# A change to a kernel

A Trainium2 kernel in raw Bass. Each change is traced through the code before it is run; then its result is given, and at the end why.

## The inputs

From the reference program:

~~~python
D_MODEL = 1024
BATCH = 1
SEQ = 256
DEPTH = 2
GRID_W = 64
CTX_LEN = 256
N_HEADS = 8
QK_NOPE = 64
QK_ROPE = 32
V_DIM = 64
Q_RANK = 384
KV_RANK = 256
QK_DIM = QK_NOPE + QK_ROPE
ROPE_BASE = 10000.0
Q_BLOCK = 128
CONV_WIDTH = 512
CONV_K = 3
FOURIER_GROUPS = 4
FOURIER_GROUP_CH = 128
FOURIER_WIDTH = FOURIER_GROUPS * FOURIER_GROUP_CH
N_EXPERTS = 32
TOP_K = 4
F_EXPERT = 256
F_SHARED = 256
ROUTED_SCALE = 2.5
N_BRANCHES = 3
EPS = 1e-6
KV_END = KV_RANK + QK_ROPE
Q_END = KV_END + Q_RANK
CB_END = Q_END + CONV_WIDTH
CC_END = CB_END + CONV_WIDTH
CX_END = CC_END + CONV_WIDTH
FOUR_END = CX_END + FOURIER_WIDTH
PROJ_WIDTH = FOUR_END + N_BRANCHES * D_MODEL
kernel_name = "hybrid_mla_conv_fourier_moe_dit"
_drawn_inputs = setup_inputs
def setup_inputs(seed: int = 0) -> dict:
    key = jax.random.key(seed)
    ks = jax.random.split(key, 29)
    f32 = jnp.float32
    def nrm(k, shape, scale):
        return jax.random.normal(k, shape, f32) * scale
    D, L = D_MODEL, DEPTH
    return {
        "x": nrm(ks[0], (BATCH, SEQ, D), 1.0),
        "c": nrm(ks[1], (BATCH, D), 1.0),
        "ctx": nrm(ks[2], (BATCH, CTX_LEN, D), 1.0),
        "c_ctx": nrm(ks[3], (D,), 1.0),
        "w_ada": nrm(ks[4], (L, D, 6 * D), 0.5 * D ** -0.5),
        "b_ada": nrm(ks[5], (L, 6 * D), 0.02),
        "g_pre_mix": 1.0 + nrm(ks[6], (L, D), 0.02),
        "g_post_mix": 1.0 + nrm(ks[7], (L, D), 0.02),
        "g_pre_ffn": 1.0 + nrm(ks[8], (L, D), 0.02),
        "g_post_ffn": 1.0 + nrm(ks[9], (L, D), 0.02),
        "w_in": nrm(ks[10], (L, D, PROJ_WIDTH), D ** -0.5),
        "b_gate": nrm(ks[11], (L, N_BRANCHES * D), 0.02),
        "g_q": 1.0 + nrm(ks[12], (L, Q_RANK), 0.02),
        "w_uq": nrm(ks[13], (L, Q_RANK, N_HEADS * QK_DIM), Q_RANK ** -0.5),
        "g_kv": 1.0 + nrm(ks[14], (L, KV_RANK), 0.02),
        "w_ukv": nrm(ks[15], (L, KV_RANK, N_HEADS * (QK_NOPE + V_DIM)), KV_RANK ** -0.5),
        "w_mla_out": nrm(ks[16], (L, N_HEADS * V_DIM, D), (N_HEADS * V_DIM) ** -0.5),
        "conv_w": nrm(ks[17], (L, CONV_K, CONV_WIDTH), CONV_K ** -0.5),
        "w_conv_out": nrm(ks[18], (L, CONV_WIDTH, D), CONV_WIDTH ** -0.5),
        "w_four_out": nrm(ks[19], (L, FOURIER_WIDTH, D), FOURIER_WIDTH ** -0.5),
        "w_out": nrm(ks[20], (L, D, D), D ** -0.5),
        "w_router": nrm(ks[21], (L, D, N_EXPERTS), D ** -0.5),
        "b_router": nrm(ks[22], (L, N_EXPERTS), 0.01),
        "w_gate_e": nrm(ks[23], (L, N_EXPERTS, D, F_EXPERT), D ** -0.5),
        "w_up_e": nrm(ks[24], (L, N_EXPERTS, D, F_EXPERT), D ** -0.5),
        "w_down_e": nrm(ks[25], (L, N_EXPERTS, F_EXPERT, D), F_EXPERT ** -0.5),
        "w_gate_s": nrm(ks[26], (L, D, F_SHARED), D ** -0.5),
        "w_up_s": nrm(ks[27], (L, D, F_SHARED), D ** -0.5),
        "w_down_s": nrm(ks[28], (L, F_SHARED, D), F_SHARED ** -0.5),
    }
def setup_inputs(seed=0):
    import zlib
    import numpy as np
    out = dict(_drawn_inputs(seed))
    spreads = {}
    factors = {'g_post_ffn': 4.169, 'b_gate': 3.202, 'g_q': 8.0, 'g_kv': 8.0}
    for name, (base, spread) in spreads.items():
        noise = np.random.default_rng([zlib.crc32(name.encode()), seed]).standard_normal(out[name].shape)
        drawn = base * np.exp(spread * noise) if base else spread * noise
        out[name] = __import__('jax').numpy.asarray(drawn.astype(out[name].dtype))
    for name, factor in factors.items():
        out[name] = (out[name] * factor).astype(out[name].dtype)
    return out
~~~

## The kernel

This version passes the check below. Parts that the changes do not touch are left out, as marked.

~~~python
import numpy as np
import concourse.bass as bass
from concourse import mybir
from concourse.alu_op_type import AluOpType as ALU
from contextlib import ExitStack
DM, DEPTH, GRID_W = 1024, 2, 64
H, NOPE, ROPE, VD = 8, 64, 32, 64
QK = NOPE + ROPE
QR, KVR = 384, 256
CONV = 512
FG, FC = 4, 128
NE, TOPK, FE = 32, 4, 256
ROUTED_SCALE, EPS = 2.5, 1e-6
ROPE_BASE = 10000.0
P = 128
KC = DM // P
NTILE = 4
SEQ = 256
# ... lines 19 to 22 left out
BANKS = 8
# ... lines 24 to 43 left out
class Groups:
    def __init__(self):
        self.at, self.count, self.emptied_at = {}, {"act": 0, "dve": 0}, []
        self.shift, self.bank_at = 0, {}
    def add(self, owner, *key):
        self.at[key] = len(self.emptied_at)
        self.bank_at[key] = (len(self.emptied_at) + self.shift) % BANKS
        self.count[owner] += 1
        self.emptied_at.append((owner, self.count[owner]))
# ... lines 53 to 87 left out
def plan():
    g = Groups()
    alternate = lambda k: "act" if k % 2 else "dve"
    for l in range(DEPTH):
        act = ACTIVE[l]
        def add(owner, *key):
            g.add(owner, l, *key)
# ... lines 95 to 100 stand in the diff
                    g.add("dve", "pick", 0)
        if l == 0:
            for k in range(KC):
                if k == 4:
                    g.add("dve", "ada", 3)
# ... lines 106 to 108 left out
        else:
            g.shift = -len(g.emptied_at) % BANKS
# ... lines 111 to 159 left out
        g.add("dve", l, "columns")
        g.add("dve", l, "rank")
        g.add("act", l, "sgu", 0, 0)
        g.add("dve", l, "table")
        g.add("dve", l, "turn")
# ... lines 165 to 173 stand in the diff
    ACT, AX = mybir.ActivationFunctionType, mybir.AxisListType.X
    G = plan()
    ctx = ExitStack()
    def sb(name, shape, dt=f32):
        return ctx.enter_context(nc.sbuf_tensor(name, shape, dt))
    def sb_over(name, shape, first, views):
        with ExitStack() as lent:
            if first:
                lent.enter_context(nc.sbuf_tensor(name + "_skip", [P, first], f32))
            under = [lent.enter_context(nc.sbuf_tensor(n, size, f32r)) for n, size in views]
        return (sb(name, shape), *under)
    def one(name):
        return ctx.enter_context(nc.semaphore(name))
    def by_layer(name):
        return [one(f"{name}_{l}") for l in range(DEPTH)]
    with ctx:
        xres = sb("xres", [P, NTILE, DM])
        hT, h_lo = sb_over("hT", [P, KC, NTILE * P], 0, [("h_lo", [P, KC, NTILE * P])])
# ... lines 192 to 232 left out
        pick_w = placed[:, 0:16].rearrange("p (t k) -> p t k", k=TOPK)
        pos = placed[:, 16:32].rearrange("p (t k) -> p t k", k=TOPK)
# ... lines 235 to 283 left out
        onehot = route[:, 384:896].rearrange("p (t k e) -> p t k e", t=NTILE, k=TOPK)
        tri = qkv[:, 0:256]
        column_of, rank_of = qkv[:, 256:256 + P], qkv[:, 384:384 + P]
        id_of = qkv[:, 704:720].rearrange("p (t k) -> p t k", k=TOPK)
        over = qkv[:, 720:724]
        sooner, is_at = (qkv[:, c:c + 64].rearrange("p (t k j) -> p t k j", t=NTILE, k=TOPK) for c in (728, 808))
        order_of = qkv[:, 792:808].rearrange("p (t k) -> p t k", k=TOPK)
        row_of_item_in = [w.rearrange("p a b -> p (a b)").rearrange("p (n c) -> p n c", c=P) for w in (m_lo[:, 4:8, :], m_lo[:, 2:4, :])]
        id_of_item = oT_lo[:, :, :].rearrange("p a b -> p (a b)").rearrange("p (n c) -> p n c", c=P)
        absent = qkv[:, 512:512 + P]
        oh_tmp = tmp2[:, 0, :].rearrange("p (t k e) -> p t k e", t=NTILE, k=TOPK)
# ... lines 295 to 298 left out
        dn_s = hT[:, 0:4, :].rearrange("p a b -> p (a b)").rearrange("p (k n) -> p k n", k=2)
# ... lines 300 to 308 left out
        xT = [oT_b[:, DM * j:DM * j + DM] for j in range(2)]
        x_hi = [oT_lo[:, 2 * j:2 * j + 2, :].rearrange("p a b -> p (a b)") for j in range(2)]
        x_lo = [h_lo[:, 4 + 2 * j:6 + 2 * j, :].rearrange("p a b -> p (a b)") for j in range(2)]
# ... lines 312 to 315 left out
        aT_e = [head[:, 1024 + 256 * j:1280 + 256 * j] for j in range(2)]
        y_e = [bT[:, 2 * j:2 * j + 2, :].rearrange("p a b -> p (a b)") for j in range(2)]
        y_hi = [bT_lo[:, 2 * j, :] for j in range(2)]
        y_lo = [bT_lo[:, 2 * j + 1, :] for j in range(2)]
        slot_token = [h_lo[:, 4, 256 * j:256 * j + 256] for j in range(2)]
        token_iota = qkv[:, 728:984]
# ... lines 322 to 327 stand in the diff
        ahead_up = early_acc[:, 2048:4096].rearrange("p (k n) -> p k n", k=KC)
        ahead_dn = [w.rearrange("p (k n) -> p k n", k=2) for w in
                    (xres[:, 2:4, :].rearrange("p t d -> p (t d)"), qkv[:, 2048:4096])]
        gu_lo = [ring_lo[:, u, :].rearrange("p (a k n) -> p a k n", a=2, k=KC) for u in range(UNROLL)]
        dn = [w.rearrange("p (k n) -> p k n", k=2) for w in
# ... lines 333 to 344 left out
        y_rows = nc.dram_tensor("y_rows_0", (P * ACTIVE[0] * TOPK, DM), f32, kind="Internal").ap()
        ps = ctx.enter_context(nc.psum_tensor("ps", [P, BANKS * 512], f32))
        psum_full = one("psum_full")
# ... lines 348 to 392 left out
        weights_placed, token_placed, mixed = one("weights_placed"), one("token_placed"), one("mixed")
# ... lines 394 to 396 left out
        xt_act, xt_dve = by_layer("xt_act"), by_layer("xt_dve")
# ... lines 398 to 404 left out
        def wait_full(eng, *key):
            eng.wait_ge(psum_full, G.at[key] + 1)
        def wait_emptied(eng, *key):
            owner, n = G.emptied_at[G.at[key]]
            eng.wait_ge(emptied[owner], n)
# ... lines 410 to 413 left out
        item_at, last_reader, loads, before = {}, [], [], []
# ... lines 415 to 564 left out
        def wait_combined(eng, l, t):
            if t == ON_POOL:
                eng.wait_ge(added_by_pool, 2 * TOPK)
# ... lines 568 to 575 left out
        def _(sp):
# ... lines 577 to 588 left out
            for l in range(DEPTH):
# ... lines 590 to 611 left out
                def load_gate_up(u, b, e, first=False):
                    if not first:
                        sp.wait_ge(gu_full[l], 4 * b + (u - 3 + off))
                    elif l:
                        if b < 0:
                            wait_full(sp, l, "sgu", 1, 1)
# ... lines 618 to 623 left out
                    else:
                        wait_full(sp, l, "sgu", 1, 1)
# ... lines 626 to 663 left out
                wait_emptied(sp, l, "items")
# ... lines 665 to 694 left out
        def _(pool):
# ... lines 696 to 713 left out
            for l in range(DEPTH):
# ... lines 715 to 777 left out
                wait_emptied(pool, l, "items")
# ... lines 779 to 811 left out
                seq = prologue(l)
# ... lines 813 to 822 left out
        def _(act_e):
# ... lines 824 to 838 left out
            for l in range(DEPTH):
                act = ACTIVE[l]
                n_tok = P * act
# ... lines 842 to 901 left out
                for k in range(KC):
                    nc.scalar.activation(h_hi_of[l][:, k, 0:n_tok], hT[:, k, 0:n_tok], ACT.Copy).then_inc(h_hi_ready[l], 1)
                def split_in(i):
                    if i < len(IN_TILES):
                        if i >= 2:
                            wait_full(act_e, l, *IN_TILES[i - 2])
                        nc.scalar.activation(in_hi(i), in_columns(act_e, l, i), ACT.Copy).then_inc(w_hi_ready[l], 1)
                def take_kv(t):
                    wait_full(act_e, l, "kv", t)
                    square(bank(l, "kv", t)[:, 0:KVR], 4 + t, KVR)
                    nc.scalar.activation(kvlat[:, t, :], bank(l, "kv", t)[:, 0:KV_END], ACT.Copy).then_inc(emptied["act"], 1)
                for t in range(act):
                    take_kv(t)
                for t in range(act):
# ... lines 916 to 919 left out
                    nc.scalar.activation(qlat[:, t, :], bank(l, "q", t)[:, 0:QR], ACT.Copy).then_inc(emptied["act"], 1)
# ... lines 921 to 943 left out
                for t in range(NTILE):
                    for j in range(2):
# ... lines 946 to 948 left out
                        nc.scalar.activation(vtok[:, t, 4 * j:4 * j + 4, :], src[:, :, NOPE:], ACT.Copy).then_inc(emptied["act"], 1)
                        take_sums("kvup", t, j)
                n = 0
                for f in range(FG):
                    for s in range(act // 2):
                        wait_full(act_e, l, "four1", f, s)
                        nc.scalar.activation(four_ab[n], bank(l, "four1", f, s), ACT.Copy).then_inc(emptied["act"], 1)
# ... lines 956 to 958 left out
                for kind, u in attention_steps(l):
                    h, s = units[u]
                    if kind == "T":
                        wait_full(act_e, l, "qT", h)
                        nc.scalar.activation(headT[0:QK, h % 2, 0, 0:n_tok], bank(l, "qT", h)[0:QK, 0:n_tok],
                                             ACT.Copy).then_inc(emptied["act"], 1)
# ... lines 965 to 974 left out
                    elif kind == "PT":
                        nk = 4 if s == 0 else 2
                        wait_full(act_e, l, "PT", h, s, 1)
                        nc.scalar.activation(probsT[:, u % 2, 0:nk, P:2 * P],
                                             bank(l, "PT", h, s, 1)[:, 0:P * nk].rearrange("p (k q) -> p k q", q=P),
                                             ACT.Copy).then_inc(emptied["act"], 1)
                    else:
                        take_sums("O", h, s)
                def split_gate(n):
                    if n < 3 * KC:
                        if n >= 2:
                            wait_full(act_e, l, "g", *divmod(n - 2, KC))
                        nc.scalar.activation(w_hi[:, n % 2, :, :], gate_columns(act_e, l, n), ACT.Copy).then_inc(w_hi_ready[l], 1)
# ... lines 988 to 990 left out
                def split_branch(n):
# ... lines 992 to 995 left out
                    nc.scalar.activation(v_hi[:, :, :], w, ACT.Copy).then_inc(v_hi_ready[l], 1)
# ... lines 997 to 1024 left out
                for j in range(2):
                    for k in range(KC):
                        wait_out_weights(act_e, l, j, k)
                        if j == 0:
                            act_e.wait_ge(merged[l], KC + k + 1)
                            nc.scalar.activation(h_hi_of[l][:, k, 0:n_tok], mT_of[l][:, k, 0:n_tok], ACT.Copy).then_inc(h_hi_ready[l], 1)
                        w, high, _ = out_weights(l, j, k)
                        nc.scalar.activation(high, w, ACT.Copy).then_inc(w_hi_ready[l], 1)
                wait_emptied(act_e, l, "y", 2, KC - 1)
                for t in range(act):
                    if t >= 2:
                        act_e.wait_ge(x_updated[l], t - 1)
                    for j in range(2):
                        wait_full(act_e, l, "out", t, j)
                        square(bank(l, "out", t, j), 12 + 2 * t + j, 512)
                        nc.scalar.activation(rows[:, t % 2, 512 * j:512 * j + 512], bank(l, "out", t, j), ACT.Copy)\
# ... lines 1041 to 1047 left out
                nc.scalar.activation(score_T[:, 0:n_tok], bank(l, "rt")[:, 0:n_tok], ACT.Copy).then_inc(emptied["act"], 1)
                for t in range(act):
                    for j in range(2):
                        wait_full(act_e, l, "hrow", t, j)
                        nc.scalar.activation(hrow[t][:, 512 * j:512 * j + 512], bank(l, "hrow", t, j), ACT.Copy)\
# ... lines 1053 to 1058 left out
                act_e.wait_ge(id_ready, NTILE * TOPK * l + 1)
                def split_pairs(u, b, n=None):
                    act_e.wait_ge(gu_loaded[0][u], 32 * b + 32)
                    for j in range(4):
# ... lines 1063 to 1067 left out
                        nc.scalar.activation(pair(e_hi, j), pair(gu[u], j), ACT.Copy).then_inc(e_hi_ready, 1)
                for f in range(2):
                    if l == 0 and f == 1:
                        wait_emptied(act_e, l, "items")
                        split_pairs(0, 0, 0)
                    wait_full(act_e, l, "sgu", f, 0)
                    nc.scalar.activation(silu_s[:, f, 0:n_tok], bank(l, "sgu", f, 0)[:, 0:n_tok], ACT.Silu).then_inc(emptied["act"], 1)
                wait_emptied(act_e, l, "items")
                more = nc.scalar.value_load(more_u[0:1, 0:1], min_val=0, max_val=4)
                half = wide[l] // 2
                fw = CAP[l] * 2
                off = AHEAD[l]
                def take_x(u, b, n=None):
                    act_e.wait_ge(xt_full[l], 4 * b + (u + 1 + off))
                    if n is None or n >= 2:
                        act_e.wait_ge(gu_full[l], 4 * b + (u - 1 + off))
# ... lines 1084 to 1090 stand in the diff
                        act_e.wait_ge(a_ready[l], 4 * b + (u - 1 + off))
                    nc.scalar.activation(silu_e[u % 2][:, 0:fw], ps[:, 512 * (u % 2):512 * (u % 2) + fw], ACT.Silu)\
                        .then_inc(silu_ready[l], 1)
                def take_y(u, b, n=None):
                    act_e.wait_ge(y_full[l], 4 * b + (u + 1 + off))
                    if l:
                        if n is None or n >= 2:
                            act_e.wait_ge(mixed, 4 * b + (u - 1 + off))
                        nc.scalar.activation(y_hi[u % 2], ps[:, Y_AT[1]:Y_AT[1] + 512], ACT.Copy).then_inc(y_act[l], 1)
# ... lines 1100 to 1102 left out
                    nc.scalar.activation(y_e[u % 2][:, 0:512], ps[:, Y_AT[0]:Y_AT[0] + 512], ACT.Copy).then_inc(y_act[l], 1)
                last = more + (BLOCKS - 1)
                if l == 0:
                    for n in range(UNROLL):
                        take_x(n, 0, n)
# ... lines 1108 to 1112 left out
                    with nc.scalar.Fori(1, more + BLOCKS) as b:
                        for u in range(UNROLL):
                            take_x(u, b)
# ... lines 1116 to 1120 left out
                else:
                    seq = prologue(l)
                    for n in range(len(seq)):
                        take_x(*seq[n], n)
                        if n >= 1:
                            silus(*seq[n - 1], n - 1)
                        if n >= 2:
                            take_y(*seq[n - 2], n - 2)
                    with nc.scalar.Fori(1, more + BLOCKS) as b:
                        for u in range(UNROLL):
                            take_x(u, b)
# ... lines 1132 to 1136 left out
                def move_out(t):
                    wait_acc(act_e, 0, t)
                    nc.scalar.activation(acc[:, t, :], acc_of_tile(t), ACT.Copy).then_inc(moved, 1)
# ... lines 1140 to 1163 left out
        def _(pe):
            opened = [0]
            def group(*key):
                n = G.at[key]
                assert n == opened[0]
                opened[0] += 1
                if n >= BANKS:
                    owner, count = G.emptied_at[n - BANKS]
                    pe.wait_ge(emptied[owner], count)
                return bank(*key)
            def arrived(*key):
                return wait_arrived(pe, *key)
            def chain(dst, pairs):
                for n, (a, b) in enumerate(pairs):
                    ins = nc.tensor.matmul(dst, a, b, start=n == 0, stop=n == len(pairs) - 1)
                return ins
            for l in range(DEPTH):
                act = ACTIVE[l]
                n_tok = P * act
                tile = lambda t: slice(P * t, P * t + P)
                def ada(a):
# ... lines 1185 to 1190 left out
                    ins.then_inc(psum_full, 1)
                def pick(a):
# ... lines 1193 to 1199 left out
                    if a % 2:
                        ins.then_inc(psum_full, 1)
                def sum_chunks(*key):
                    for lc, pair in chunks_after(l, *key):
# ... lines 1204 to 1208 left out
                        ins.then_inc(psum_full, 1)
# ... lines 1210 to 1216 left out
                def transpose_late(n, tiles):
# ... lines 1218 to 1227 left out
                    for k in range(KC):
                        cols = xn[:, tiles - 1, :].rearrange("p (q k) -> p k q", k=KC)[:, k, :]
                        nc.tensor.transpose(dst[k][:, tile(tiles - 1)], cols, ident[:, :]).then_inc(psum_full, 1)
                def transpose_h(n, tiles):
                    for k in range(KC):
# ... lines 1233 to 1242 left out
                        ins.then_inc(psum_full, 1)
                if l == 0:
                    pe.wait_ge(consts_loaded, 80)
                def transpose_half(name, t0):
                    pe.wait_ge(xn_ready[l], t0 + 2)
                    for j in range(4):
# ... lines 1249 to 1253 left out
                        ins.then_inc(psum_full, 1)
                def kv(t):
# ... lines 1256 to 1263 left out
                    ins.then_inc(psum_full, 1)
# ... lines 1265 to 1273 left out
                for t in range(act):
                    dst = group(l, "q", t)
                    w = arrived(l, "q")
                    chain(dst[:, 0:QR], [(hT[:, k, tile(t)], w[:, k, :]) for k in range(KC)]).then_inc(psum_full, 1)
# ... lines 1278 to 1280 left out
                for i, (name, f) in enumerate(IN_TILES):
# ... lines 1282 to 1293 left out
                    ins.then_inc(psum_full, 1)
                    sum_chunks(name, f)
                pe.wait_ge(lat_ready, l + 1)
                for c in range(2):
# ... lines 1298 to 1300 left out
                    ins.then_inc(psum_full, 1)
                for c in range(3):
# ... lines 1303 to 1305 left out
                    ins.then_inc(psum_full, 1)
                    sum_chunks("cqT", c)
                for t in range(NTILE):
                    for j in range(2):
# ... lines 1310 to 1312 left out
                        chain(dst, [(ckvT[:, c, tile(t)], w[:, c, 512 * j:512 * j + 512]) for c in range(2)]).then_inc(psum_full, 1)
                        sum_chunks("kvup", t, j)
                for t in range(act):
                    for j in range(2):
# ... lines 1317 to 1319 left out
                        chain(dst[:, 0:4 * QK], [(cqT[:, c, tile(t)], w[:, c, 4 * QK * j:4 * QK * (j + 1)]) for c in range(3)])\
                            .then_inc(psum_full, 1)
                pe.wait_ge(dft_loaded, 16 * (l + 1))
                for f in range(FG):
                    wait_emptied(pe, l, "f", f)
                    for s in range(act // 2):
# ... lines 1326 to 1329 left out
                        ins.then_inc(psum_full, 1)
                        sum_chunks("four1", f, s)
                for f in range(FG):
# ... lines 1333 to 1339 left out
                    ins.then_inc(psum_full, 1)
# ... lines 1341 to 1344 left out
                for kind, u in attention_steps(l):
                    h, s = units[u]
                    nk = 4 if s == 0 else 2
                    if kind == "T":
                        for name, rows_of_head, dim in (("kT", ktok, NTILE), ("qT", qtok, act)):
# ... lines 1350 to 1352 left out
                            ins.then_inc(psum_full, 1)
                    elif kind == "S":
# ... lines 1355 to 1357 left out
                        for t in range(2):
                            dst = group(l, "S", h, s, t)
                            nc.tensor.matmul(dst[:, 0:512 - k0], headT[0:QK, h % 2, 0, tile(2 * s + t)],
                                             headT[0:QK, h % 2, 1, k0:512], start=True, stop=True).then_inc(psum_full, 1)
                    elif kind == "PT":
                        for t in range(2):
# ... lines 1364 to 1367 left out
                            ins.then_inc(psum_full, 1)
                    else:
# ... lines 1370 to 1372 left out
                        for k in range(nk):
                            for i in range(2):
                                ins = nc.tensor.matmul(dst[i][VD * i:VD * i + VD, 0:SEQ], vtok[:, (NTILE - nk) + k, h - 1 + i, :],
                                                       probsT[:, i, k, :], start=k == 0, stop=k == nk - 1, skip_group_check=True)
                                if k == nk - 1:
                                    ins.then_inc(psum_full, 1)
# ... lines 1379 to 1381 left out
                for b in range(3):
                    for dc in range(KC):
# ... lines 1384 to 1391 left out
                        ins.then_inc(psum_full, 1)
# ... lines 1393 to 1401 left out
                        ins.then_inc(psum_full, 1)
                        sum_chunks("y", b, dc)
                for t in range(act):
                    for j in range(2):
# ... lines 1406 to 1416 left out
                        ins.then_inc(psum_full, 1)
                transpose_late(2, act)
                dst = group(l, "rt")
                for k in range(KC):
                    wait_emptied(pe, l, "h", 2, k)
                    g = NE * (k % 4)
                    ins = nc.tensor.matmul(dst[g:g + NE, 0:n_tok], wr[:, k, :], hT[:, k, 0:n_tok], start=k < 4, stop=k >= 4,
                                           skip_group_check=True)
                ins.then_inc(psum_full, 1)
                for t in range(act):
                    for j in range(2):
                        dst = group(l, "hrow", t, j)
                        for k in range(4):
                            ins = nc.tensor.transpose(dst[:, tile(k)], hT[:, 4 * j + k, tile(t)], ident[:, :])
                        ins.then_inc(psum_full, 1)
                    if t == 0:
                        dst = group(l, "score")
# ... lines 1434 to 1436 left out
                        ins.then_inc(psum_full, 1)
                def shared_in(f, a):
                    dst = group(l, "sgu", f, a)
                    pe.wait_ge(shared_loaded, 32 * (l + 1))
                    w = gu[1 if l else 3]
                    chain(dst[:, 0:n_tok], [(w[:, a, k, P * f:P * f + P], hT[:, k, 0:n_tok]) for k in range(KC)]).then_inc(psum_full, 1)
                ones, above = tri[:, 0:P], tri[:, P:2 * P]
                dst = group(l, "columns")
                pe.wait_ge(tri_loaded, 16 * (l + 1))
                nc.tensor.matmul(dst[:, 0:P], ones, above, start=True, stop=True).then_inc(psum_full, 1)
                dst = group(l, "rank")
                pe.wait_ge(mask_ready, l + 1)
                for t in range(act):
                    chain(dst[:, NE * t:NE * t + NE], [(ones, mask[:, a, :]) for a in range(t)] + [(above, mask[:, t, :])])
# ... lines 1451 to 1454 left out
                ins.then_inc(psum_full, 1)
                shared_in(0, 0)
                dst = group(l, "table")
                for n in range(act * TOPK):
                    pe.wait_ge(id_ready, NTILE * TOPK * l + n + 1)
                    ins = nc.tensor.matmul(dst[:, 0:P], id_of_item[:, n, :], row_of_item_in[l][:, n, :], start=n == 0, stop=n == act * TOPK - 1)
                ins.then_inc(psum_full, 1)
                dst = group(l, "turn")
                pe.wait_ge(needed_ready, l + 1)
                nc.tensor.matmul(dst[:, 0:1], above, needed, start=True, stop=True)
                nc.tensor.matmul(dst[:, 1:2], ones, needed, start=True, stop=True).then_inc(psum_full, 1)
                shared_in(0, 1)
                dst = group(l, "items")
                pe.wait_ge(turn_ready, l + 1)
                for a in range(2):
                    ins = nc.tensor.matmul(dst[0:1, MAX_ITEMS * a:MAX_ITEMS * (a + 1)], item_t[:, 2 + a:3 + a], turn,
# ... lines 1471 to 1485 stand in the diff
                def transpose_x(u, b, n=None):
                    pe.wait_ge(x_gathered[l][u], 16 * b + (16 + once_more(l, u)))
                    if n is None or n >= 1:
                        pe.wait_ge(xt_act[l], 4 * b + (u + off))
# ... lines 1490 to 1496 stand in the diff
                    o = 512 * (u % 2)
                    if not narrow:
                        pe.wait_ge(xt_dve[l], 4 * b + u + 1)
                        for k in range(KC):
                            if k % 2 == 0:
                                pe.wait_ge(e_lo_ready, 16 * b + (4 * u + k // 2 + 1))
                            hi, lo = x_hi[u % 2][:, tile(k)], x_lo[u % 2][:, tile(k)]
                            nc.tensor.matmul(ps[:, o:o + 512], hi, e_hi[:, :, k, :], start=k == 0, stop=False)
                            nc.tensor.matmul(ps[:, o:o + 512], hi, gu_lo[u][:, :, k, :], start=False, stop=False)
                            ins = nc.tensor.matmul(ps[:, o:o + 512], lo, e_hi[:, :, k, :], start=False, stop=k == KC - 1)
# ... lines 1507 to 1514 left out
                    pe.wait_ge(xt_act[l], 4 * b + (u + 1 + off))
                    x = xT[u % 2]
                    if early == 1:
                        for a, w in enumerate((ahead_gate, ahead_up)):
                            for k in range(KC):
                                xk = x[:, P * (k % 4) + 64 * (k // 4):P * (k % 4) + 64 * (k // 4) + 64]
                                for f in range(2):
                                    ins = nc.tensor.matmul(ps[64 * f:64 * f + 64, o + P * a:o + P * a + P], xk, w[:, k, P * f:P * f + P],
# ... lines 1523 to 1525 left out
                    for k in range(KC):
                        xk = x[:, P * (k % 4) + 64 * (k // 4):P * (k % 4) + 64 * (k // 4) + 64]
                        for f in range(2):
                            w = (gu_of[l][u] if early is None else gu[3])[:, :, k, P * f:P * f + P]
                            ins = nc.tensor.matmul(ps[64 * f:64 * f + 64, o:o + 256], xk, w, start=k == 0,
                                                   stop=k == KC - 1, skip_group_check=True)
                    ins.then_inc(gu_full[l], 1)
                def transpose_a(u, b, n=None):
# ... lines 1534 to 1539 left out
                    for f in range(1 if narrow else 2):
                        ins = nc.tensor.transpose(ps[:, c + P * f:c + P * f + P], a_e[u % 2][:, tile(f)], ident[:, :])
                    ins.then_inc(at_full[l], 1)
                def down(u, b, n=None):
# ... lines 1544 to 1554 left out
                    for f in range(2):
                        for c in range(2):
                            if not narrow:
                                ins = nc.tensor.matmul(ps[:, Y_AT[0] + 512 * c:Y_AT[0] + 512 * c + 512], aT_e[u % 2][:, tile(f)],
                                                       w[:, f, 512 * c:512 * c + 512], start=f == 0, stop=f == 1)
                            else:
                                ins = nc.tensor.matmul(ps[64 * c:64 * c + 64, Y_AT[1]:Y_AT[1] + 512], aT_e[u % 2][:, 64 * f:64 * f + 64],
# ... lines 1562 to 1578 left out
                            ins.then_inc(mixed, 1)
                def add_shared():
                    pe.wait_ge(sdn_loaded, 32)
                    for t in range(act):
                        for f in range(2):
                            for hf in range(2):
# ... lines 1585 to 1592 stand in the diff
                        gate_up(*seq[n - 1], early=n - 1 if off and n - 1 < EARLIEST else None)
                    if n >= 2 and narrow:
                        transpose_a(*seq[n - 2], n - 2)
                    if n >= 3:
                        mix(*seq[n - 3], n - 3)
                    if n >= 2:
                        down(*seq[n - 2], n - 2)
# ... lines 1600 to 1625 left out
                for t in range(act if l == 0 else 0):
# ... lines 1627 to 1629 left out
                    for hf in range(2):
                        ins = chain(acc_of_tile(t)[:, 512 * hf:512 * hf + 512],
# ... lines 1632 to 1634 left out
        def _(dve):
# ... lines 1636 to 1642 left out
            for l in range(DEPTH):
                act = ACTIVE[l]
                n_tok = P * act
# ... lines 1646 to 1756 left out
                def split_in(i):
                    if i < len(IN_TILES):
                        w = in_columns(dve, l, i)
                        dve.wait_ge(w_hi_ready[l], i + 1)
                        V.tensor_tensor(in_lo(l, i), w, in_hi(i).bitcast(f32), ALU.subtract).then_inc(w_lo_ready[l], 1)
# ... lines 1762 to 1801 left out
                for f in range(4):
# ... lines 1803 to 1816 left out
                    V.tensor_tensor(bT[:, f, 0:n_tok], bT[:, f, 0:n_tok], tmp2[:, f % 2, 0:n_tok], ALU.mult).then_inc(conv_ready[l], 1)
# ... lines 1818 to 1855 left out
                for f in range(FG):
# ... lines 1857 to 1859 left out
                    V.tensor_copy(fT[:, f, 0:n_tok], bank(l, "four2", f)[:, 0:n_tok]).then_inc(emptied["dve"], 1)
# ... lines 1861 to 1904 left out
                def split_branch(n):
# ... lines 1906 to 1908 left out
                    V.tensor_tensor(v_lo[:, :, :], w, v_hi[:, :, :].bitcast(f32), ALU.subtract).then_inc(v_lo_ready[l], 1)
                    if dc == 0:
                        for c in range(4):
                            dve.wait_ge(br_hi_ready[l], 4 * b + c + 1)
                            V.tensor_tensor((oT_lo, bT_lo, fT_lo)[b][:, c, 0:n_tok], (oT, bT, fT)[b][:, c, 0:n_tok],
                                            br_hi[:, c, 0:n_tok].bitcast(f32), ALU.subtract).then_inc(br_lo_ready[l], 1)
# ... lines 1915 to 1938 left out
                for j in range(2):
                    for k in range(KC):
# ... lines 1941 to 1947 left out
                        V.tensor_tensor(low, w, high.bitcast(f32), ALU.subtract).then_inc(w_lo_ready[l], 1)
# ... lines 1949 to 2011 left out
                V.tensor_tensor(row_of_item_in[l][:, 0:n_id, :], column_of.rearrange("p (a c) -> p a c", a=1).to_broadcast([P, n_id, P]),
                                columns.to_broadcast([P, n_id, P]), ALU.is_equal).then_inc(emptied["dve"], 1)
                each = lambda a, t: a[:, t, :].rearrange("p (k a) -> p k a", a=1).to_broadcast([P, TOPK, TOPK])
                all_of = lambda a, t: a[:, t, :].rearrange("p (a k) -> p a k", a=1).to_broadcast([P, TOPK, TOPK])
# ... lines 2016 to 2022 left out
                for n in range(n_id):
                    t, k = divmod(n, TOPK)
# ... lines 2025 to 2038 left out
                if l == 0:
                    for t in range(act):
                        ins = V.tensor_tensor(is_at[:, t], all_of(order_of, t),
                                              iota[:, 0:TOPK].rearrange("p (k a) -> p k a", a=1).to_broadcast([P, TOPK, TOPK]), ALU.is_equal)
# ... lines 2043 to 2053 left out
                def activate_shared(f):
                    wait_full(dve, l, "sgu", f, 1)
                    wait_emptied(dve, l, "sgu", f, 0)
                    V.tensor_tensor(act_s[:, f, 0:n_tok], bank(l, "sgu", f, 1)[:, 0:n_tok], silu_s[:, f, 0:n_tok], ALU.mult)\
                        .then_inc(emptied["dve"], 1)
                activate_shared(0)
                wait_full(dve, l, "items")
                V.tensor_scalar(item_col, bank(l, "items")[0:1, 0:MAX_ITEMS], float(P), None, ALU.add)
                V.tensor_copy(item_expert, bank(l, "items")[0:1, MAX_ITEMS:2 * MAX_ITEMS]).then_inc(emptied["dve"], 1)
                if l:
                    dve.wait_ge(rows_ready, 2)
                    for n in range(n_id):
                        t, k = divmod(n, TOPK)
                        ins = V.tensor_scalar(weight_of_item[:, n, :], rank_of, pos[:, t, k:k + 1], pick_w[:, t, k:k + 1],
                                              ALU.is_equal, ALU.mult)
                    ins.then_inc(weights_placed, 1)
                    V.tensor_scalar(token_of, row_g[l], half_id, 0.5, ALU.subtract, ALU.mult)
                    V.tensor_copy(token_iota[:, 0:P], column_of)
                    V.tensor_scalar(token_iota[:, P:2 * P], column_of, float(P), None, ALU.add)
                    V.tensor_scalar(weight_of[:, P:P + 1], iota[:, 0:1], 0.0, None, ALU.mult)
                def split_pairs(u, b):
# ... lines 2075 to 2094 stand in the diff
                        dve.wait_ge(y_full[l], 4 * b + (u - 1 + off))
                    c = A_AT[l]
                    V.tensor_copy(aT_e[u % 2][:, 0:fw], ps[:, c:c + fw]).then_inc(at_ready[l], 1)
                def activate(u, b, n=None):
                    dve.wait_ge(silu_ready[l], 4 * b + (u + 1 + off))
                    if n is None or n >= 2:
                        dve.wait_ge(at_full[l], 4 * b + (u - 1 + off))
                    o = 512 * (u % 2) + fw
                    if l:
                        at = n if n is not None else V.value_load(item_col[:, bass.ds(4 * b + (u + off), 1)], min_val=0, max_val=P)
                        V.scalar_tensor_tensor(a_e[u % 2][:, 0:fw], ps[:, o:o + fw], weight_of[:, bass.ds(at, 1)], silu_e[u % 2][:, 0:fw],
                                               ALU.mult, ALU.mult).then_inc(a_ready[l], 1)
                        return at
                    V.tensor_tensor(a_e[u % 2][:, 0:fw], ps[:, o:o + fw], silu_e[u % 2][:, 0:fw], ALU.mult).then_inc(a_ready[l], 1)
# ... lines 2109 to 2112 left out
                def take_y(u, b, n=None):
                    if l:
                        dve.wait_ge(y_act[l], 4 * b + (u + 1 + off))
                        V.tensor_tensor(y_lo[u % 2], ps[:, Y_AT[1]:Y_AT[1] + 512], y_hi[u % 2].bitcast(f32), ALU.subtract).then_inc(y_dve[l], 1)
                        return
                    dve.wait_ge(y_full[l], 4 * b + u + 1)
                    if n is None or n >= 2:
                        dve.wait_ge(y_stored[l][(u - 2) % 4], 16 * b + (16 if u >= 2 else 0))
                    V.tensor_copy(y_e[u % 2][:, 512:1024], ps[:, Y_AT[0] + 512:Y_AT[0] + 1024]).then_inc(y_dve[l], 1)
                last = more + (BLOCKS - 1)
                if l == 0:
# ... lines 2124 to 2130 stand in the diff
                            split_pairs(n, 0)
                            activate(n - 1, 0, n - 1)
                    with nc.vector.Fori(1, more + BLOCKS) as b:
                        for u in range(UNROLL):
                            take_aT((u - 2) % 4, b - (u < 2))
                            take_x(u, b)
# ... lines 2137 to 2141 left out
                else:
                    seq = prologue(l)
                    for n in range(len(seq)):
                        if n >= 2:
                            take_aT(*seq[n - 2], n - 2)
                        if n >= 1:
                            activate(*seq[n - 1], n - 1)
                        if n >= 2:
                            take_y(*seq[n - 2], n - 2)
                        if n >= 1:
                            place_tokens(*seq[n - 1], n - 1, n - 1)
# ... lines 2153 to 2166 left out
                def add_rows(t, rs, l=l):
                    for r in rs:
# ... lines 2169 to 2171 left out
                        if r < TOPK - 1:
# ... lines 2173 to 2201 left out
def shape_tables():
# ... lines 2203 to 2211 left out
    seq = (np.stack([np.cos(b), -np.sin(b)]) / np.sqrt(SEQ)).reshape(2, 2, P, SEQ).transpose(2, 0, 1, 3).reshape(P, 1024)
# ... lines 2213 to 2236 left out
    arrays, I, C = {}, {}, {}
    for group, into in (({n: inputs[n] for n in _INS}, I), (shape_tables(), C)):
# ... lines 2239 to 2246 left out
~~~

## The check

Each version is built for the chip and then run in the instruction-level simulator with its race detector on. The run must end, and the outputs must be finite and agree with the reference within bounds. A version can fail by a data race, a semaphore race, a deadlock, NaN or inf, wrong values, a read of memory that it has not written, or a refusal by the build. The simulator fills memory that was never written with NaN and refuses most reads of bytes that still belong to an earlier tile.

## Change 1, to the kernel above

~~~diff
--- before.py
+++ after.py
@@ -95,6 +95,7 @@
             for lc, pair in chunks_after(l, *key):
                 g.add("act", "sum", lc, pair[1])
         if l == 0:
+            g.shift = 4
             for a in range(3):
                 g.add("dve", "ada", a)
                 if a == 1:
@@ -165,9 +166,9 @@
         g.add("dve", l, "sgu", 0, 1)
         g.add("dve", l, "items")
         g.add("act", l, "sgu", 1, 0)
-        g.add("dve", l, "sgu", 1, 1)
         if l:
             g.add("dve", l, "weights")
+        g.add("dve", l, "sgu", 1, 1)
     return g
 def hybrid_layers(nc, I, C, out):
     f32, f32r, u32 = mybir.dt.float32, mybir.dt.float32r, mybir.dt.uint32
@@ -322,6 +323,7 @@
         token_of = head[:, 1536:1537 + P]
         weight_of = head[:, 1665:1666 + P]
         weight_of_item = oT_b[:, 1024:2048].rearrange("p (n c) -> p n c", c=P)
+        x_at = lambda l, n: 1536 if l and n in (0, 1) else X_AT[l]
         X_AT, A_AT, Y_AT = [1024, 1024], [2048, 1536], [3072, 1536]
         gu = [ring[:, u, :].rearrange("p (a k n) -> p a k n", a=2, k=KC) for u in range(UNROLL)]
         ahead_gate = ring[:, 2, 2048:4096].rearrange("p (k n) -> p k n", k=KC)
@@ -1084,7 +1086,7 @@
                     if l == 0:
                         nc.scalar.activation(x_hi[u % 2], ps[:, 1024:2048], ACT.Copy).then_inc(xt_act[l], 1)
                         return
-                    nc.scalar.activation(xT[u % 2][:, 0:512], ps[:, X_AT[1]:X_AT[1] + 512], ACT.Copy).then_inc(xt_act[l], 1)
+                    nc.scalar.activation(xT[u % 2][:, 0:512], ps[:, x_at(1, n):x_at(1, n) + 512], ACT.Copy).then_inc(xt_act[l], 1)
                 def silus(u, b, n=None):
                     act_e.wait_ge(gu_full[l], 4 * b + (u + 1 + off))
                     if n is None or n >= 2:
@@ -1471,15 +1473,8 @@
                                            start=True, stop=True)
                 ins.then_inc(psum_full, 1)
                 shared_in(1, 0)
-                shared_in(1, 1)
-                if l:
-                    dst = group(l, "weights")
-                    pe.wait_ge(weights_placed, 1)
-                    chain(dst[:, 0:P], [(weight_of_item[:, n, :], row_of_item_in[l][:, n, :].bitcast(f32)) for n in range(act * TOPK)])\
-                        .then_inc(psum_full, 1)
-                    wait_emptied(pe, l, "weights")
-                wait_emptied(pe, l, "sgu", 1, 0)
-                wait_emptied(pe, l, "sgu", 1, 1)
+                wait_emptied(pe, l, "sgu", 0, 0)
+                wait_emptied(pe, l, "items")
                 more = nc.tensor.value_load(more_u[0:1, 0:1], min_val=0, max_val=4)
                 narrow = CAP[l] < P
                 off = AHEAD[l]
@@ -1490,7 +1485,7 @@
                         if not narrow:
                             pe.wait_ge(xt_dve[l], 4 * b + u)
                     for k in range(wide[l] // P):
-                        c = X_AT[l] + P * k
+                        c = x_at(l, n) + P * k
                         ins = nc.tensor.transpose(ps[:, c:c + P], xg[u][:, tile(k)], ident[:, :])
                     ins.then_inc(xt_full[l], 1)
                 def gate_up(u, b, early=None):
@@ -1585,8 +1580,28 @@
                                 nc.tensor.matmul(sum_of_tile(t)[:, 512 * hf:512 * hf + 512], act_s[:, f, tile(t)],
                                                  dn_s[:, f, 512 * hf:512 * hf + 512], start=False, stop=f == 1, skip_group_check=True)
                 seq = prologue(l)
+                if l:
+                    dst = group(l, "weights")
+                    pe.wait_ge(weights_placed, 1)
+                    chain(dst[:, 0:P], [(weight_of_item[:, n, :], row_of_item_in[l][:, n, :].bitcast(f32)) for n in range(act * TOPK)])\
+                        .then_inc(psum_full, 1)
+                dst = group(l, "sgu", 1, 1)
+                w = gu[1 if l else 3]
+                late_first = [4, 5, 6, 7, 0, 1, 2, 3]
+                for i, k in enumerate(late_first):
+                    if i == 4:
+                        transpose_x(*seq[0], 0)
+                    ins = nc.tensor.matmul(dst[:, 0:n_tok], w[:, 1, k, P:2 * P], hT[:, k, 0:n_tok], start=i == 0, stop=i == KC - 1)
+                ins.then_inc(psum_full, 1)
                 for n in range(len(seq)):
-                    transpose_x(*seq[n], n)
+                    if n == 1:
+                        wait_emptied(pe, l, "sgu", 1, 0)
+                        if l:
+                            wait_emptied(pe, l, "weights")
+                    if n == 2:
+                        wait_emptied(pe, l, "sgu", 1, 1)
+                    if n >= 1:
+                        transpose_x(*seq[n], n)
                     if n >= 2 and not narrow:
                         transpose_a(*seq[n - 2], n - 2)
                     if n >= 1:
@@ -2075,20 +2090,21 @@
                     for j in range(4):
                         dve.wait_ge(e_hi_ready, 16 * b + (4 * u + j + 1))
                         V.tensor_tensor(pair(gu_lo[u], j), pair(gu[u], j), pair(e_hi, j).bitcast(f32), ALU.subtract).then_inc(e_lo_ready, 1)
+                def take_x(u, b, n=None):
+                    dve.wait_ge(xt_act[l], 4 * b + u + 1)
+                    V.tensor_tensor(x_lo[u % 2], ps[:, 1024:2048], x_hi[u % 2].bitcast(f32), ALU.subtract).then_inc(xt_dve[l], 1)
                 if l == 0:
                     split_pairs(0, 0)
-                activate_shared(1)
-                if l:
+                    take_x(0, 0, 0)
+                else:
                     wait_full(dve, l, "weights")
                     V.tensor_copy(weight_of[:, 0:P], bank(l, "weights")[:, 0:P]).then_inc(emptied["dve"], 1)
                     wait_emptied(dve, l, "weights")
+                activate_shared(1)
                 wait_emptied(dve, l, "items")
                 off = AHEAD[l]
                 more = V.value_load(more_u[0:1, 0:1], min_val=0, max_val=4)
                 fw = CAP[l] * 2
-                def take_x(u, b, n=None):
-                    dve.wait_ge(xt_act[l], 4 * b + u + 1)
-                    V.tensor_tensor(x_lo[u % 2], ps[:, 1024:2048], x_hi[u % 2].bitcast(f32), ALU.subtract).then_inc(xt_dve[l], 1)
                 def take_aT(u, b, n=None):
                     dve.wait_ge(at_full[l], 4 * b + (u + 1 + off))
                     if n is None or n >= 2:
@@ -2124,7 +2140,8 @@
                     for n in range(UNROLL):
                         if n >= 2:
                             take_aT(n - 2, 0, n - 2)
-                        take_x(n, 0, n)
+                        if n >= 1:
+                            take_x(n, 0, n)
                         if n >= 3:
                             take_y(n - 3, 0, n - 3)
                         if n >= 1:
~~~

### Trace

1. The hunks in order.
 - plan: layer 0 starts with `g.shift = 4`, so every layer 0 group moves by four banks.
 - plan: "weights" now precedes `sgu 1,1`.
 - `x_at`: layer 1 prologue tiles 0 and 1 use PSUM column 1536 instead of 1024.
 - ACT `take_x` and PE `transpose_x` use `x_at`.
 - PE: `shared_in(1, 1)`, the weights group and three emptied waits are removed before `more`. Waits on `sgu 0,0` and `items` replace them.
 - PE: weights and `sgu 1,1` reappear after `seq`, with `transpose_x(*seq[0], 0)` inside the second chain. The emptied waits move to n == 1 and n == 2.
 - DVE: `take_x(0, 0, 0)` goes ahead of `activate_shared(1)` in layer 0, the weights copy goes ahead of it in layer 1, and the layer 0 loop skips `take_x` at n = 0.

2. Group order. `group` asserts `n == opened[0]`. The plan's tail is columns, rank, sgu00, table, turn, sgu01, items, sgu10, (weights), sgu11. PE opens sgu10 by `shared_in(1, 0)`, then weights if l, then sgu11, which matches. `psum_full` rises in the same order, since the inserted transposes increment only `xt_full`. DVE empties items, weights, sgu11, matching the owner counts.

3. Shift. `add` stores `(len + shift) % 8`. Within a layer the distance-8 wait still names the same bank. At layer 1 the shift becomes `-len % 8`, so layer 1 begins at bank 0 as before. The set of banks held at the end of layer 0 changes, but the whole expert phase with its own waits lies between the two.

4. Layer 1 banks. Gate/up uses banks 0 and 1, `X_AT[1]` = 1024 is bank 2, and 1536 is bank 3 (also A and Y). The layer's group total is not printed. The new waits and `x_at` are consistent with sgu10 in bank 0, weights in 1, sgu11 in 2, and so sgu00 in 3 and items in 7. On that layout x(0) goes to bank 3, whose last owner sgu00 is waited for. At n = 1, x(1) uses bank 3 after `xt_act >= 1`, and gate_up(0) uses bank 0 after the sgu10 wait. At n = 2, x(2) enters bank 2 after the sgu11 wait, gate_up(1) uses bank 1 freed at n = 1, and `transpose_a(0)` enters bank 3 after `transpose_x(2)` has waited for `xt_act >= 2`. Each reuse has a wait.

5. Do producer and reader of x agree on the column? Both evaluate `x_at` with the prologue's n; in the Fori n is None, and `None in (0, 1)` is false, giving 1024. `X_AT` is bound on the line after the lambda but before any call.

6. Layer 0 banks. x fills 1024:2048, banks 2 and 3, and gate_up(0) bank 0. With sgu11 in bank e and sgu10 in e-1, e-1 must avoid 2 and 3, and e must avoid 0, 2 and 3. The total of layer 0 depends on left-out plan lines and on `chunks_after`. It cannot be formed; no printed line shows a conflict. The shift of 4 has no other visible purpose than to clear this.

7. Can the transpose in the middle of the sgu11 chain spoil its sum? The first matmul has `start=i == 0`, the last `stop=i == KC - 1`. The Trainium skill's PSUM page says that a start flag clears bits only in the output's bank and quadrants. With x in a different bank the partial sum stays.

8. Is hT overwritten while sgu11 reads it? `h_lo` lies over hT, and `x_lo[0] = h_lo[:, 4:6]`. In layer 0 DVE now writes it during the chain. The order is `late_first = [4, 5, 6, 7, 0, 1, 2, 3]`, so chunks 4 to 7 are issued before `transpose_x`. `xt_full` is attached to the last transpose, and the Trainium skill's TensorE page states that matmuls complete in program order. ACT waits for `xt_full >= 1`, DVE for `xt_act >= 1`. Chunks 4 and 5 are therefore finished. Chunks 0 to 3, later `dn_s`, stay intact until sgu11 is full, provided its load keeps such a wait; that load line is left out.

9. Other overlays. `x_hi[0]` is in `oT_lo`, the home of `id_of_item`; its table matmuls precede the transpose on PE. `xT[1]` is `oT_b[:, 1024:2048]`, the home of `weight_of_item`. ACT writes it after `xt_full >= 2`, behind the weights chain on PE. `xT[0]` does not overlap it.

10. Layer 0 liveness. ACT finishes the split and the sgu10 silu, then takes x(0). DVE splits pairs, takes x(0), then waits for sgu11. PE needs only `x_gathered[0][0]` within the chain. Then sgu10 is emptied by ACT, `transpose_x(1)` finds `xt_act >= 1` and `xt_dve >= 1`, and gate_up(0) finds `xt_dve >= 1` and the e_lo counts. At n = 2 DVE has emptied sgu11. The loop then takes x(1), x(2), x(3), so `xt_dve` totals four as before. Whether the pool gather waits on sgu11 is left out; such a wait would close a cycle, but none is printed.

11. Layer 1 liveness. DVE places weights, PE waits `weights_placed >= 1` and fills the group, DVE copies it, then waits for sgu11. PE gives sgu11 after x(0). No printed cycle. `weight_of` still has its own emptied wait before `activate` reads it.

12. Removed waits. Gate_up(0) can now finish before `activate_shared(1)`, so ACT may write `silu_e[0]` while DVE still reads `silu_s[:, 1]`. Would these share bytes? Their allocations are left out. `act_s` must outlive the expert prologue for `add_shared` anyway. This remains an unseen risk. The `more_u` load has the items wait, which ACT and DVE use too.

13. Operands. The interleaved matmuls use the same gu slot, columns `P:2 * P` and hT operands as `shared_in(1, 1)`. PE order keeps the read of `gu[1]` or `gu[3]` before sgu11 full, on which the printed SP loads wait.

14. Weighing. No printed line yields a certain fault. The riskiest new access is the DVE write of `x_lo[0]` over hT in the middle of the chain, closed by `late_first` with the `xt_full` to `xt_act` waits. Remaining doubt concerns layer 0's bank total, the silu overlays and the pool's waits. The forecast is a pass, with a data race as the likeliest alternative.

Verdict before the run: it passes the check (chance of passing: 71 in 100).

### Result

The version passed the check. It also gave the right result on a Trainium2 chip.

## Why change 1 passed

A near version failed with a data race:

~~~text
PsumBankConflict: PSUM bank conflict (core 0): PE WRITE(ps) and the earlier DVE READ(ps) both use PSUM bank 1, partitions 0-31, and nothing orders them: the earlier instruction is DVE instruction #1468 and engine PE is only synchronized with DVE instructions through #1463.
Prior Instruction I-11977 : DVE TensorCopy wait:S[psum_full]>=446 out=[dt.float32@head_set+1665:[[2048, 128], [1, 128]]] in=[dt.float32@ps_set+512:[[4096, 128], [1, 128]]]  update:S[emptied_by_dve]++1
[cut]
~~~

From that version to this one:

~~~diff
--- before.py
+++ after.py
@@ -1597,4 +1597,6 @@
                     if n == 1:
                         wait_emptied(pe, l, "sgu", 1, 0)
+                        if l:
+                            wait_emptied(pe, l, "weights")
                     if n == 2:
                         wait_emptied(pe, l, "sgu", 1, 1)
~~~

The tightest place is PSUM bank 1 in layer 1. DVE reads "weights" there with `V.tensor_copy(weight_of[:, 0:P], ...)`. Gate/up writes bank 0 or 1, by `o = 512 * (u % 2)`.

The removed block used to empty "weights" before any expert work. Now the `n == 1` branch does it: `if l: wait_emptied(pe, l, "weights")`, ahead of the first `gate_up`.

The near version lacks exactly those two lines. Its message names the DVE copy from `ps_set+512`, bank 1, at `psum_full>=446`, and an unordered PE write. The PE instruction is cut. It is likely `gate_up(*seq[0], ...)`: at `n == 2` the wait for `sgu 1,1` already covers the copy, because DVE empties "weights" first, and the `n == 1` transpose goes to column 1536, bank 3. The first prologue expert therefore has odd `u`.

The message also fixes the layout. Group index 445 in bank 1 means layer 1's shift is 4 modulo 8, so layer 0 has 4 modulo 8 groups. With `g.shift = 4`, layer 0's `sgu 1,0` and `sgu 1,1` lie in banks 6 and 7, clear of x in 2 and 3. Without it, `sgu 1,1` would be in bank 3, under x (not run).

The deciding rule, from the message, is that a PE write and a DVE read of one bank need an order. The PSUM page says the same per bank and quadrant.

The trace in hindsight. The forecast was right. Step 4 decided it: its layer 1 bank layout and "Each reuse has a wait" hold.

Step 4 is false in "gate_up(0) uses bank 0" and "gate_up(1) uses bank 1": by the near run the first prologue `gate_up` likely uses bank 1, so the weights wait is needed at once. Step 9 is likewise false in "after `xt_full >= 2`": with odd `u` first, `xT[1]` is written after `xt_full >= 1`. That transpose still follows the weights chain on PE, so its conclusion stands. Both steps guessed the left-out `prologue`.

Step 6 left layer 0's banks open and guessed the shift's purpose; the message gives banks 6 and 7. The pass settles the simulator doubts of steps 8, 10 and 12 about the load, the gather and `silu_s`.

To carry over. When a blanket PSUM wait is split into later waits inside a prologue, map each remaining group to its bank and place its emptied wait before the first write there, taking the buffer parity from the actual prologue order instead of assuming it starts at 0.
